# A change to a kernel

A Trainium2 kernel in raw Bass for eight cores. Each change is traced through the code before it is run; then its result is given, and at the end why.

## The reference

~~~python
import math
import jax, jax.numpy as jnp
from jax import lax
import numpy as np
D_MODEL = 1024
BATCH = 16
SEQ = 2048
DEPTH = 2
CHUNK = 64
N_MIXERS = 2
N_A = (DEPTH + 1) // 2
N_B = DEPTH // 2
CONV_W = 3
CONV_GROUPS = 16
HG_EXPAND = 128
HG_HEADS = D_MODEL // HG_EXPAND
HG_DV = D_MODEL // HG_HEADS
MEM_LEN = 256
X_HEADS = 4
X_HEAD_DIM = D_MODEL // X_HEADS
D_FF = ((8 * D_MODEL // 3 + 255) // 256) * 256
EPS = 1e-6
kernel_name = "hybrid_shortconv_hgrn2_memxattn"
def rmsnorm(x, g):
    xf = x.astype(jnp.float32)
    y = xf * lax.rsqrt(jnp.mean(xf * xf, axis=-1, keepdims=True) + EPS)
    return (y * g.astype(jnp.float32)).astype(x.dtype)
def short_conv_mixer(h, w_in, w_conv, w_out):
    s = h.shape[1]
    gb, gc, u = jnp.split(h @ w_in, 3, axis=-1)
    u = gc * u
    up = jnp.pad(u, ((0, 0), (CONV_W - 1, 0), (0, 0)))
    z = sum(w_conv[j] * up[:, j:j + s] for j in range(CONV_W))
    return (gb * z) @ w_out
def _gla_chunk_step(state, inp):
    q, k, v, logg = inp
    c = q.shape[2]
    b = jnp.cumsum(logg, axis=2)
    o_inter = jnp.einsum('bhtk,bhkv->bhtv', q * jnp.exp(b), state)
    tri = jnp.tril(jnp.ones((c, c), dtype=bool))
    dec = jnp.where(tri[None, None, :, :, None],
                    b[:, :, :, None, :] - b[:, :, None, :, :], -jnp.inf)
    attn = jnp.einsum('bhtk,bhsk,bhtsk->bhts', q, k, jnp.exp(dec))
    o_intra = jnp.einsum('bhts,bhsv->bhtv', attn, v)
    b_last = b[:, :, -1:, :]
    new_state = (jnp.exp(b_last[:, :, 0, :])[..., None] * state
                 + jnp.einsum('bhsk,bhsv->bhkv', k * jnp.exp(b_last - b), v))
    return new_state, o_inter + o_intra
def hgrn2_mixer(h, w_in, w_out, g_norm, lb):
    bsz, s, _ = h.shape
    q, f, i, og = jnp.split(h @ w_in, 4, axis=-1)
    q = jax.nn.silu(q.astype(jnp.float32))
    lbf = lb.astype(jnp.float32)
    g = lbf + (1.0 - lbf) * jax.nn.sigmoid(f.astype(jnp.float32))
    k = 1.0 - g
    logg = jnp.log(g)
    nc = s // CHUNK
    def to_chunks(t, d):
        return t.astype(jnp.float32).reshape(bsz, nc, CHUNK, HG_HEADS, d).transpose(1, 0, 3, 2, 4)
    xs = (to_chunks(q, HG_EXPAND), to_chunks(k, HG_EXPAND), to_chunks(i, HG_DV), to_chunks(logg, HG_EXPAND))
    s0 = jnp.zeros((bsz, HG_HEADS, HG_EXPAND, HG_DV), jnp.float32)
    _, o = lax.scan(_gla_chunk_step, s0, xs)
    o = o.transpose(1, 0, 3, 2, 4).reshape(bsz, s, HG_HEADS, HG_DV)
    o = rmsnorm(o, g_norm.reshape(HG_HEADS, HG_DV))
    o = o.reshape(bsz, s, D_MODEL).astype(h.dtype) * jax.nn.silu(og)
    return o @ w_out
def memory_cross_attn(h, mem_n, w_q, w_kv, w_o):
    bsz, s, _ = h.shape
    q = (h @ w_q).reshape(bsz, s, X_HEADS, X_HEAD_DIM)
    k, v = jnp.split(mem_n @ w_kv, 2, axis=-1)
    k = k.reshape(bsz, -1, X_HEADS, X_HEAD_DIM)
    v = v.reshape(bsz, -1, X_HEADS, X_HEAD_DIM)
    sc = jnp.einsum('bshd,bmhd->bhsm', q.astype(jnp.float32), k.astype(jnp.float32)) * (X_HEAD_DIM ** -0.5)
    p = jax.nn.softmax(sc, axis=-1).astype(h.dtype)
    o = jnp.einsum('bhsm,bmhd->bshd', p, v).reshape(bsz, s, D_MODEL)
    return o @ w_o
def swiglu(h, w_in, w_out):
    a, b = jnp.split(h @ w_in, 2, axis=-1)
    return (jax.nn.silu(a) * b) @ w_out
def setup_inputs(seed: int = 0) -> dict:
    key = jax.random.key(seed)
    ks = jax.random.split(key, 24)
    d = D_MODEL
    def w(k, shape, fan_in):
        return jax.random.normal(k, shape, jnp.float32) * fan_in ** -0.5
    def gain(k, shape):
        return 1.0 + 0.02 * jax.random.normal(k, shape, jnp.float32)
    return {
        "x": jax.random.normal(ks[0], (BATCH, SEQ, d), jnp.float32),
        "mem": jax.random.normal(ks[1], (BATCH, MEM_LEN, d), jnp.float32),
        "norm_mix": gain(ks[2], (DEPTH, d)),
        "conv_w_in": w(ks[3], (N_A, d, 3 * d), d),
        "conv_w": w(ks[4], (N_A, CONV_W, d), CONV_W),
        "conv_w_out": w(ks[5], (N_A, d, d), d),
        "hgrn_w_in": w(ks[6], (N_B, d, 4 * d), d),
        "hgrn_w_out": w(ks[7], (N_B, d, d), d),
        "hgrn_norm": gain(ks[8], (N_B, d)),
        "hgrn_lb": 0.5 * jax.random.normal(ks[9], (DEPTH, d), jnp.float32),
        "norm_xattn": gain(ks[10], (DEPTH, d)),
        "norm_mem": gain(ks[11], (DEPTH, d)),
        "xattn_w_q": w(ks[12], (DEPTH, d, d), d),
        "xattn_w_kv": w(ks[13], (DEPTH, d, 2 * d), d),
        "xattn_w_o": w(ks[14], (DEPTH, d, d), d),
        "norm_ffn": gain(ks[15], (DEPTH, d)),
        "ffn_w_in": w(ks[16], (DEPTH, d, 2 * D_FF), d),
        "ffn_w_out": w(ks[17], (DEPTH, D_FF, d), D_FF),
        "final_norm": gain(ks[18], (d,)),
    }
def reference(x, mem, norm_mix, conv_w_in, conv_w, conv_w_out, hgrn_w_in, hgrn_w_out, hgrn_norm, hgrn_lb,
              norm_xattn, norm_mem, xattn_w_q, xattn_w_kv, xattn_w_o, norm_ffn, ffn_w_in, ffn_w_out, final_norm):
    lb_all = jnp.cumsum(jax.nn.softmax(hgrn_lb.astype(jnp.float32), axis=0), axis=0)
    lb_all = lb_all - lb_all[0:1]
    for i in range(DEPTH):
        h = rmsnorm(x, norm_mix[i])
        if i % N_MIXERS == 0:
            j = i // N_MIXERS
            y = short_conv_mixer(h, conv_w_in[j], conv_w[j], conv_w_out[j])
        else:
            j = i // N_MIXERS
            y = hgrn2_mixer(h, hgrn_w_in[j], hgrn_w_out[j], hgrn_norm[j], lb_all[i])
        x = x + y
        h = rmsnorm(x, norm_xattn[i])
        x = x + memory_cross_attn(h, rmsnorm(mem, norm_mem[i]), xattn_w_q[i], xattn_w_kv[i], xattn_w_o[i])
        h = rmsnorm(x, norm_ffn[i])
        x = x + swiglu(h, ffn_w_in[i], ffn_w_out[i])
    return rmsnorm(x, final_norm)
~~~

## The kernel

This version passes the check below. Parts that the changes do not touch are left out, as marked.

~~~python
import numpy as np
from contextlib import ExitStack
import concourse.bass as bass
import concourse.mybir as mybir
from concourse.bass_utils import run_bass_kernel_spmd
F32 = mybir.dt.float32
BF16 = mybir.dt.bfloat16
ALU = mybir.AluOpType
AF = mybir.ActivationFunctionType
D = 1024
DFF = 2816
MEM = 256
EPS = 1e-6
NSLOT = 4
EPOCH = 4096
ENGINES = ("pe", "act", "dve", "pool", "sp")
class Op:
    __slots__ = ("eng", "fn", "reads", "writes", "dma", "idx", "waits", "signal", "count", "semkey")
    def __init__(self, eng, fn, reads, writes, dma):
        self.eng = eng
        self.fn = fn
        self.reads = tuple(reads)
        self.writes = tuple(writes)
        self.dma = dma
        self.waits = {}
        self.signal = False
        self.count = 0
        self.semkey = None
class Prog:
    def __init__(self):
        self.ops = []
    def add(self, eng, fn, reads=(), writes=(), dma=None):
        op = Op(eng, fn, reads, writes, dma)
        op.idx = len(self.ops)
        self.ops.append(op)
        return op
    def pe(self, fn, reads=(), writes=()):
        return self.add("pe", fn, reads, writes)
    def act(self, fn, reads=(), writes=()):
        return self.add("act", fn, reads, writes)
    def dve(self, fn, reads=(), writes=()):
        return self.add("dve", fn, reads, writes)
    def pool(self, fn, reads=(), writes=()):
        return self.add("pool", fn, reads, writes)
    def dma(self, q, stream, fn, reads=(), writes=()):
        return self.add(q, fn, reads, writes, dma=stream)
    def analyze(self, force_signal=()):
# ... lines 48 to 50 left out
        for op in self.ops:
# ... lines 52 to 64 left out
            for d in deps:
                a = self.ops[d]
                if a.dma is not None:
                    nd.append(d)
                    continue
                if op.dma is None and a.eng == op.eng and a.eng == "pe":
                    continue
                if d > best.get(a.eng, -1):
# ... lines 73 to 87 left out
        for op in self.ops:
            if not op.signal:
                continue
            if op.dma is not None:
                key = ("dma", op.dma)
                cnt[key] = cnt.get(key, 0) + 16
                op.count = cnt[key]
            else:
                r = raw.get(op.eng, 0)
                key = ("eng", op.eng, r // EPOCH)
# ... lines 98 to 119 left out
    def emit(self, sems, block, final_waits=()):
        per = {e: [o for o in self.ops if o.eng == e] for e in ENGINES}
        def run(name):
            def body(eng):
                for op in per[name]:
                    for k, v in op.waits.items():
                        eng.wait_ge(sems[k], v)
                    ins = op.fn(eng)
                    if op.signal:
                        ins.then_inc(sems[op.semkey], 16 if op.dma is not None else 1)
                if name == "sp":
                    for k, v in final_waits:
                        eng.wait_ge(sems[k], v)
            return body
# ... lines 134 to 138 left out
FFN_GROUPS = ((0, 8), (8, 8), (16, 6))
def layer_pieces(l):
    out = []
    if l % 2 == 0:
# ... lines 143 to 146 left out
        for p in range(2):
            out.append(("out", ("conv", p, 8), [("conv_w_out", j, 0, 8, p * 512, 512, 0)]))
    else:
        j = l // 2
        for p in range(4):
# ... lines 152 to 175 left out
def all_pieces():
    res = []
    for l in range(2):
        res.append(layer_pieces(l))
    return res
# ... lines 181 to 195 left out
def _fm(v):
    return np.asarray(v, np.float32).reshape(8, 128).T
CST_COLS = {}
def pack_consts(inputs):
    cols = []
    off = [0]
    def put(name, arr):
        CST_COLS[name] = (off[0], arr.shape[1])
        off[0] += arr.shape[1]
        cols.append(arr)
# ... lines 206 to 211 left out
    put("gn", _fm(inputs["hgrn_norm"][0]))
    for jj in range(3):
        put("cw%d" % jj, _fm(inputs["conv_w"][0][jj]))
    for jj in range(2):
        put("lb%d" % jj, _fm(inputs["hgrn_lb"][jj]))
    return np.ascontiguousarray(np.concatenate(cols, axis=1))
def const_tables():
    s = np.arange(128)
    tri = (s[:, None] <= s[None, :]).astype(np.float32)
    ident = np.eye(128, dtype=np.float32)
    return np.ascontiguousarray(np.concatenate([ident, tri], axis=1))
def build_program(S, NSEQ, nsub=6, final=True):
    NT = S // 512
    NL = S // 128
# ... lines 226 to 232 left out
    xd = nc.dram_tensor("xT", [NSEQ, D, S], F32, kind="ExternalInput").ap()
    md = nc.dram_tensor("memT", [NSEQ, D, MEM], F32, kind="ExternalInput").ap()
    wpd = nc.dram_tensor("wp", [npieces, 128, 8 * 512], F32, kind="ExternalInput").ap()
    cstd = nc.dram_tensor("cst", [128, ncst], F32, kind="ExternalInput").ap()
    ctabd = nc.dram_tensor("ctab", [128, 256], F32, kind="ExternalInput").ap()
    od = nc.dram_tensor("outT", [NSEQ, D, S], F32, kind="ExternalOutput").ap()
    P = Prog()
    es = ExitStack()
    sb = lambda name, shape, dt: es.enter_context(nc.sbuf_tensor(name, shape, dt))
    xT = sb("xT_sb", [128, 8, S], F32)
    hT = sb("hT_sb", [128, 8, S], BF16)
    aT = sb("aT_sb", [128, 8, S], BF16)
    slots = [sb("slot%d" % i, [128, 8, 512], BF16) for i in range(NSLOT)]
    NF, NB = 11, 12
    big = sb("F_sb", [128, NF, 512], F32)
# ... lines 248 to 275 left out
    psb = [es.enter_context(nc.psum_tensor("ps%d" % i, [128, 512], F32)) for i in range(8)]
    ps_state = {"n": 0}
    ps_state["ring"] = list(range(8))
    def nps():
        r = ps_state["ring"]
        b = r[ps_state["n"] % len(r)]
        ps_state["n"] += 1
        return b
    def cc(name, c=None):
        o, n = CST_COLS[name]
        if c is None:
            return cst[:, o:o + n]
        return cst[:, o + c:o + c + 1]
    P.dma("sp", "cst0", lambda e: e.dma_start(out=cst[:], in_=cstd), writes=["cst"])
    P.dma("sp", "cst1", lambda e: e.dma_start(out=ctab, in_=ctabd), writes=[("F", 10)])
    P.dve(lambda e: e.tensor_copy(out=identb[:], in_=ctab[:, 0:128]), reads=[("F", 10)], writes=["identb"])
    P.dve(lambda e: e.tensor_copy(out=maskb[:], in_=ctab[:, 128:256]), reads=[("F", 10)], writes=["maskb"])
# ... lines 293 to 303 left out
    def xtok(c, tt):
        return ("x", c, tt)
    def htok(tt):
        return ("h", tt)
    def atok(c, tt):
        return ("a", c, tt)
    def norm_squares(src_fn, N, reads, btmps, cs):
        for c in cs:
            bi = btmps[c % len(btmps)]
            P.act(lambda e, c=c, bi=bi: e.activation(out=Bp[bi][:, 0:N], in_=src_fn(c), func=AF.Square),
                  reads=[reads(c)], writes=[("B", bi)])
    def norm_sums(pb, N, btmps, cs):
        for c in cs:
            bi = btmps[c % len(btmps)]
            P.pe(lambda e, c=c, bi=bi: e.matmul(psb[pb][:, 0:N], lhsT=onesb[:], rhs=Bp[bi][:, 0:N],
                                                start=(c == 0), stop=(c == 7)),
                 reads=[("B", bi), "onesb"], writes=[("ps", pb)])
    def norm_root(N, ftmp, pb):
        P.act(lambda e: e.activation(out=Fp[ftmp][:, 0:N], in_=psb[pb][:, 0:N], func=AF.Ln,
                                     bias=EPS, scale=1.0 / D),
              reads=[("ps", pb)], writes=[("F", ftmp)])
        P.act(lambda e: e.activation(out=Fp[ftmp][:, 0:N], in_=Fp[ftmp][:, 0:N], func=AF.Exp, scale=-0.5),
              reads=[("F", ftmp)], writes=[("F", ftmp)])
    def norm_apply(src_fn, g_name, N, reads, out_fn, out_writes, ftmp, cs):
        for c in cs:
            P.dve(lambda e, c=c: e.scalar_tensor_tensor(out=out_fn(c), in0=src_fn(c), scalar=cc(g_name, c),
                                                        in1=Fp[ftmp][:, 0:N], op0=ALU.mult, op1=ALU.mult),
                  reads=[reads(c), ("F", ftmp), "cst"], writes=[out_writes(c)])
    def norm_scale(src_fn, g_name, N, reads, out_fn, out_writes, ftmp, pb):
        norm_root(N, ftmp, pb)
        norm_apply(src_fn, g_name, N, reads, out_fn, out_writes, ftmp, range(8))
    def norm_tile(src_fn, g_name, N, reads, out_fn, out_writes, ftmp, btmps):
        pb = nps()
        n = len(btmps)
        for c0 in range(0, 8, n):
            cs = range(c0, min(8, c0 + n))
            norm_squares(src_fn, N, reads, btmps, cs)
            norm_sums(pb, N, btmps, cs)
        norm_scale(src_fn, g_name, N, reads, out_fn, out_writes, ftmp, pb)
    pending = []
    def flush():
        while pending:
            pending.pop(0)()
    def norm_late(src_fn, g_name, N, reads, out_fn, out_writes, ftmp, after=None):
        btmps = list(range(8))
        norm_squares(src_fn, N, reads, btmps, range(8))
        def rest():
            pb = nps()
            norm_sums(pb, N, btmps, range(8))
            norm_scale(src_fn, g_name, N, reads, out_fn, out_writes, ftmp, pb)
            if after is not None:
                after()
        pending.append(rest)
    def out_stage(slot, stok, info, after_tile=None):
        _, p, nkc = info
        for tt in range(NT):
            ts = slice(tt * 512, (tt + 1) * 512)
            for mo in range(4):
                pb = nps()
                ca = p * 4 + mo
                for kc in range(nkc):
                    P.pe(lambda e, kc=kc, mo=mo, pb=pb, ts=ts: e.matmul(
                        psb[pb][:], lhsT=slot[:, kc, mo * 128:(mo + 1) * 128], rhs=aT[:, kc, ts],
                        start=(kc == 0), stop=(kc == nkc - 1)),
                        reads=[stok, atok(kc, tt)], writes=[("ps", pb)])
                P.dve(lambda e, ca=ca, pb=pb, ts=ts: e.tensor_tensor(out=xT[:, ca, ts], in0=psb[pb][:],
                                                                     in1=xT[:, ca, ts], op=ALU.add),
                      reads=[("ps", pb), xtok(ca, tt)], writes=[xtok(ca, tt)])
            if after_tile is not None:
                after_tile(tt)
    def norm_args(g_name, tt):
        ts = slice(tt * 512, (tt + 1) * 512)
        return (lambda c: xT[:, c, ts], g_name, 512, lambda c: xtok(c, tt), lambda c: hT[:, c, ts], lambda c: htok(tt))
    def norm_one(g_name, tt, late=None):
        args = norm_args(g_name, tt)
        if late is None:
            norm_tile(*args, ftmp=9 + tt % 2, btmps=list(range(8)))
        else:
            norm_late(*args, ftmp=late)
    def lagged(g_name, late):
        def hook(tt):
            if tt >= 1:
                norm_one(g_name, tt - 1)
            if tt == NT - 1:
                norm_one(g_name, tt, late)
        return hook
    vstate = {"n": 0}
    def conv_in(slot, stok, m, tts):
        for tt in tts:
            ts = slice(tt * 512, (tt + 1) * 512)
# ... lines 394 to 396 left out
            if tt == 0:
                P.pool(lambda e, vb=vb: e.memset(vb[:, 0:2], 0.0), writes=[vtk])
            else:
                P.pool(lambda e, vb=vb: e.tensor_copy(out=vb[:, 0:2], in_=car[:, m, :]), reads=[("car", m)], writes=[vtk])
            pbs = []
            for sec in range(3):
                pb = nps()
                pbs.append(pb)
                for kc in range(8):
                    P.pe(lambda e, kc=kc, sec=sec, pb=pb, ts=ts: e.matmul(
                        psb[pb][:], lhsT=slot[:, kc, sec * 128:(sec + 1) * 128], rhs=hT[:, kc, ts],
                        start=(kc == 0), stop=(kc == 7)),
                        reads=[stok, htok(tt)], writes=[("ps", pb)])
            pgb, pgc, pu = pbs
            fu, fz = 2 + (tt % 2), 4 + (tt % 2)
# ... lines 412 to 419 left out
            P.act(lambda e, vb=vb, fz=fz, m=m: e.activation(out=Fp[fz], in_=vb[:, 2:514], func=AF.Copy,
                                                            scale=cc("cw2", m)),
                  reads=[vtk, "cst"], writes=[("F", fz)])
            P.dve(lambda e, vb=vb, fz=fz, m=m: e.scalar_tensor_tensor(out=Fp[fz], in0=vb[:, 1:513],
# ... lines 424 to 430 left out
            P.dve(lambda e, pgb=pgb, fz=fz, m=m, ts=ts: e.tensor_tensor(out=aT[:, m, ts], in0=psb[pgb][:],
                                                                        in1=Fp[fz], op=ALU.mult),
                  reads=[("ps", pgb), ("F", fz)], writes=[atok(m, tt)])
    def conv_stage(take, free, after):
        held = [take() for _ in range(4)]
        k = 0
        for tts in ((0, 1), (2,), (3,)):
            for m in range(4):
                for tt in tts:
                    conv_in(*held[m], m, (tt,))
                    if k in after:
                        after[k]()
                    k += 1
                if tts == (3,):
                    free()
        for m in range(4, 8):
            conv_in(*take(), m, range(NT))
            free()
    def ffn_in(slot, stok, lc0):
        for tt in range(NT):
            if tt == 1:
                flush()
            ts = slice(tt * 512, (tt + 1) * 512)
            for l2 in range(2):
                pa, pbk = nps(), nps()
                for (pb, co) in ((pa, l2 * 128), (pbk, 256 + l2 * 128)):
                    for kc in range(8):
                        P.pe(lambda e, kc=kc, pb=pb, co=co, ts=ts: e.matmul(
                            psb[pb][:], lhsT=slot[:, kc, co:co + 128], rhs=hT[:, kc, ts],
                            start=(kc == 0), stop=(kc == 7)),
                            reads=[stok, htok(tt)], writes=[("ps", pb)])
                fs = 6 + ((2 * tt + l2) % 2)
                lc = lc0 + l2
# ... lines 464 to 468 left out
    def bfview(ap, n):
        return ap.rearrange("p a b -> p (a b)").bitcast(BF16).rearrange("p (c t) -> p c t", c=n)
    memf = big[:, 0:4, :].rearrange("p a (b t) -> p (a b) t", b=2)
    memn = bfview(big[:, 4:6, :], 8)
    kT = bfview(big[:, 6:8, :], 8)
    vT = bsm[:, 8:12, :].rearrange("p a (b t) -> p (a b) t", b=2)
    Mh = aT[:, 0:4, :].rearrange("p a (b t) -> p (a b) t", b=2)
    VW = aT[:, 4:8, :].rearrange("p a (b t) -> p (a b) t", b=2)
    PT = [bfview(big[:, 4 * i:4 * i + 4, :], 8) for i in range(2)]
    PT_tok = [[("F", 4 * i + j) for j in range(4)] for i in range(2)]
    Ex = [big[:, 8:10, :].rearrange("p a b -> p (a b)"),
          gqk[:, 0:2, :].rearrange("p a b -> p (a b)")[:, 0:2048].bitcast(F32)]
    Ex_tok = [[("F", 8), ("F", 9)], [("gq", 0), ("gq", 1)]]
    Pn = [gqk[:, 2 + i, 0:1024] for i in range(2)]
    def m_tok(c):
        return [atok(c // 2, 2 * (c % 2)), atok(c // 2, 2 * (c % 2) + 1)]
    def w_tok(j):
        return m_tok(8 + j)
    def xa_mem(seq):
        mv = md[seq].rearrange("(c p) t -> p c t", p=128)
        P.dma("sp", "mem", lambda e: e.dma_start(out=memf, in_=mv), writes=[("F", i) for i in range(4)])
    def xa_memnorm(l):
        norm_tile(lambda c: memf[:, c, :], "g_mem%d" % l, MEM, lambda c: ("F", c // 2),
                  lambda c: memn[:, c, :], lambda c: ("F", 4 + c // 4), ftmp=8, btmps=[8, 9, 10, 11])
    def copy_out(k, out, src, scale, reads, writes):
        if k % 2 == 0:
            P.act(lambda e: e.activation(out=out, in_=src, func=AF.Copy, scale=scale), reads=reads, writes=writes)
        elif scale == 1.0:
            P.dve(lambda e: e.tensor_copy(out=out, in_=src), reads=reads, writes=writes)
        else:
            P.dve(lambda e: e.tensor_scalar(out=out, in0=src, scalar1=scale, scalar2=None, op0=ALU.mult),
                  reads=reads, writes=writes)
    def xa_chan(slot, stok, p, dst, dtok, scale):
        for jj in range(2):
            pb = nps()
            for k2 in range(2):
                j = jj * 2 + k2
                for kc in range(8):
                    P.pe(lambda e, kc=kc, j=j, k2=k2, pb=pb: e.matmul(
                        psb[pb][:, k2 * 256:(k2 + 1) * 256], lhsT=slot[:, kc, j * 128:(j + 1) * 128], rhs=memn[:, kc, :],
                        start=(kc == 0 and k2 == 0), stop=(kc == 7 and k2 == 1)),
                        reads=[stok, ("F", 4), ("F", 5)], writes=[("ps", pb)])
            d0 = p * 4 + jj * 2
            copy_out(jj, dst[:, d0:d0 + 2, :].rearrange("p a b -> p (a b)"), psb[pb][:], scale, [("ps", pb)], dtok(d0))
    def xa_fold(slot, stok, p):
        for cq in range(4):
            c = p * 4 + cq
            for hp in range(2):
                pb = nps()
                for h2 in range(2):
                    h = hp * 2 + h2
                    for dd in range(2):
                        P.pe(lambda e, h=h, h2=h2, dd=dd, pb=pb, cq=cq: e.matmul(
                            psb[pb][:, h2 * 256:(h2 + 1) * 256], lhsT=slot[:, 2 * h + dd, cq * 128:(cq + 1) * 128],
                            rhs=kT[:, 2 * h + dd, :], start=(h2 == 0 and dd == 0), stop=(h2 == 1 and dd == 1)),
                            reads=[stok, ("F", 6), ("F", 7)], writes=[("ps", pb)])
                copy_out(hp, Mh[:, c, hp * 512:(hp + 1) * 512], psb[pb][:], 1.0, [("ps", pb)], m_tok(c))
    def xa_vw(slot, stok, p):
        for j in range(8):
            h, mc = j // 2, j % 2
            pb = nps()
            for dd in range(2):
                P.pe(lambda e, dd=dd, pb=pb, h=h, mc=mc: e.matmul(
                    psb[pb][:], lhsT=vT[:, 2 * h + dd, mc * 128:(mc + 1) * 128], rhs=slot[:, 2 * h + dd, :],
                    start=(dd == 0), stop=(dd == 1)),
                    reads=[stok, ("B", 8 + h)], writes=[("ps", pb)])
            copy_out(j, VW[:, j, p * 512:(p + 1) * 512], psb[pb][:], 1.0, [("ps", pb)], w_tok(j))
    def xa_stage(take, free, g_next):
        S_BANKS, T_BANKS, O_BANKS = [0, 1, 2, 3], [4, 5], [6, 7]
        ps_state["ring"] = list(range(8))
        scale = 1.0 / 16.0
        for p in range(2):
            xa_chan(*take(), p, kT, lambda d0: [("F", 6 + d0 // 4)], scale)
            free()
        for p in range(2):
            xa_fold(*take(), p)
            free()
            if p == 0:
                flush()
        NS = 4 * NT
        nout = {"n": 0}
        def scores(k):
            e_i = k % 2
            tt = k // 4
            tk = slice(k * 128, (k + 1) * 128)
            for hp in range(2):
                pb = S_BANKS[2 * e_i + hp]
                for c in range(8):
                    P.pe(lambda e, c=c, hp=hp, pb=pb: e.matmul(
                        psb[pb][:], lhsT=hT[:, c, tk], rhs=Mh[:, c, hp * 512:(hp + 1) * 512],
                        start=(c == 0), stop=(c == 7)),
                        reads=[htok(tt)] + m_tok(c), writes=[("ps", pb)])
            for hp in range(2):
                pb = S_BANKS[2 * e_i + hp]
                P.dve(lambda e, hp=hp, pb=pb: e.tensor_reduce(
                    out=xmx[e_i][:, 2 * hp:2 * hp + 2], in_=psb[pb][:].rearrange("p (h t) -> p h t", h=2),
                    axis=mybir.AxisListType.X, op=ALU.max, negate=True),
                    reads=[("ps", pb)], writes=[("xmx", e_i, hp)])
                for h2 in range(2):
                    h = 2 * hp + h2
                    P.act(lambda e, h=h, h2=h2, pb=pb: e.activation(
                        out=Ex[e_i][:, h * 256:(h + 1) * 256], in_=psb[pb][:, h2 * 256:(h2 + 1) * 256], func=AF.Exp,
                        bias=xmx[e_i][:, h:h + 1], scale=1.0, accum_out=xden[e_i][:, h:h + 1]),
                        reads=[("ps", pb), ("xmx", e_i, hp)], writes=Ex_tok[e_i] + [("xden", e_i)])
        def normalise(k):
            e_i = k % 2
            P.dve(lambda e: e.reciprocal(out=xden[e_i][:], in_=xden[e_i][:]), reads=[("xden", e_i)],
                  writes=[("xden", e_i)])
            rb = xden[e_i][:].unsqueeze(2).to_broadcast([128, 4, 256])
            P.pool(lambda e: e.tensor_tensor(out=Pn[e_i].rearrange("p (h t) -> p h t", h=4),
                                             in0=Ex[e_i].rearrange("p (h t) -> p h t", h=4), in1=rb, op=ALU.mult),
                   reads=Ex_tok[e_i] + [("xden", e_i)], writes=[("gk", e_i)])
        def turn(k):
            e_i, tt, s_ = k % 2, k // 4, k % 4
            pb = T_BANKS[k % 2]
            pv = psb[pb][:].bitcast(BF16)
            for j in range(8):
                P.pe(lambda e, j=j: e.transpose(pv[:, j * 128:(j + 1) * 128], Pn[e_i][:, j * 128:(j + 1) * 128], identb[:]),
                     reads=[("gk", e_i), "identb"], writes=[("ps", pb)])
            P.act(lambda e: e.activation(out=PT[tt % 2][:, :, s_ * 128:(s_ + 1) * 128],
                                         in_=pv[:, 0:1024].rearrange("p (j t) -> p j t", j=8), func=AF.Copy),
                  reads=[("ps", pb)], writes=PT_tok[tt % 2])
        def emit_out(tt, q):
            ts = slice(tt * 512, (tt + 1) * 512)
            for ca in (2 * q, 2 * q + 1):
                pb = O_BANKS[nout["n"] % 2]
                nout["n"] += 1
                for j in range(8):
                    P.pe(lambda e, j=j, ca=ca, pb=pb: e.matmul(
                        psb[pb][:], lhsT=VW[:, j, ca * 128:(ca + 1) * 128], rhs=PT[tt % 2][:, j, :],
                        start=(j == 0), stop=(j == 7)),
                        reads=PT_tok[tt % 2] + w_tok(j), writes=[("ps", pb)])
                P.dve(lambda e, ca=ca, pb=pb: e.tensor_tensor(out=xT[:, ca, ts], in0=psb[pb][:], in1=xT[:, ca, ts],
                                                              op=ALU.add),
                      reads=[("ps", pb), xtok(ca, tt)], writes=[xtok(ca, tt)])
            a = norm_args(g_next, tt)
            norm_squares(a[0], 512, a[3], list(range(8)), (2 * q, 2 * q + 1))
        LAG = 2
        for k in range(NS + LAG + 4):
            if k < NS:
                scores(k)
            if 2 <= k < 6:
                ps_state["ring"] = O_BANKS
                if k < 4:
                    xa_chan(*take(), k - 2, vT, lambda d0: [("B", 8 + d0 // 2)], 1.0)
                else:
                    xa_vw(*take(), k - 4)
                free()
            n = k - 4 - LAG
            m = n - 4
            if m >= 0:
                tt = m // 4
                a = norm_args(g_next, tt)
                if m % 4 == 0:
                    pb = T_BANKS[k % 2] if k >= NS + LAG else T_BANKS[(k + 1) % 2]
                    norm_sums(pb, 512, list(range(8)), range(8))
                    norm_root(512, 10, pb)
                norm_apply(*a, 10, (2 * (m % 4), 2 * (m % 4) + 1))
            if n >= 0:
                emit_out(n // 4, n % 4)
            if LAG - 1 <= k < NS + LAG - 1:
                normalise(k - LAG + 1)
            if LAG <= k < NS + LAG:
                turn(k - LAG)
        ps_state["ring"] = list(range(8))
        def rest():
            a = norm_args(g_next, NT - 1)
            pb = nps()
            norm_sums(pb, 512, list(range(8)), range(8))
            norm_scale(*a, 9, pb)
        pending.append(rest)
    def gla_stage(take, free):
        ps_state["ring"] = [0, 1, 2]
        for i in range(2):
            P.dve(lambda e, i=i: e.memset(gat[i], 0.0), writes=[("B", 8 + i)])
        XF = bsm[:, 10:12, :].rearrange("p a b -> p (a b)").bitcast(F32)
        TH = ((0, 1), (2, 3))
        LB, EM = (4, 5), (6, 7)
        SQ = ((8, 9), (10, 11))
# ... lines 648 to 650 left out
        def F(i):
            return XF if i == 11 else big[:, i, :]
        def ft(*ix):
            out = []
            for i in ix:
                out.extend([("B", 10), ("B", 11)] if i == 11 else [("F", i)])
            return out
        def pss():
            b = 3 + small["n"] % 2
            small["n"] += 1
            return b
        def pair(ix):
            return big[:, ix[0]:ix[0] + 2, :]
        def heads(ap):
            return ap.rearrange("p (h t) -> p h t", h=2)
        def fm_block(u, s, col):
            p, tt = units[u]
            slot, stk = wts[p][s]
            ts = slice(tt * 512, (tt + 1) * 512)
            pb = nps()
            for kc in range(8):
                P.pe(lambda e, kc=kc: e.matmul(psb[pb][:], lhsT=slot[:, kc, col:col + 128], rhs=hT[:, kc, ts],
                                               start=(kc == 0), stop=(kc == 7)),
                     reads=[stk, htok(tt)], writes=[("ps", pb)])
            return pb
        fbank = {}
        def d_f(u, h):
            fbank[h] = fm_block(u, 0, 256 + h * 128)
        def e_f(u, h):
            t, pb = TH[u % 2][h], fbank[h]
            P.act(lambda e: e.activation(out=F(t), in_=psb[pb][:], func=AF.Tanh, scale=0.5),
                  reads=[("ps", pb)], writes=ft(t))
        def d_q(u, h):
            t = SQ[u % 2][h]
            pb = fm_block(u, 0, h * 128)
            P.act(lambda e: e.activation(out=F(t), in_=psb[pb][:], func=AF.Silu),
                  reads=[("ps", pb)], writes=ft(t))
        def d_og(u, h):
            p, tt = units[u]
            ca = 2 * p + h
            pb = fm_block(u, 1, 256 + h * 128)
            P.act(lambda e: e.activation(out=aT[:, ca, tt * 512:(tt + 1) * 512], in_=psb[pb][:], func=AF.Silu),
                  reads=[("ps", pb)], writes=[atok(ca, tt)])
        def d_i(u, i):
            p, tt = units[u]
            par = u % 2
            slot, stk = wts[p][1]
            pb = nps()
            for t2 in range(2):
                tk = slice(tt * 512 + (2 * i + t2) * 128, tt * 512 + (2 * i + t2 + 1) * 128)
                for kc in range(8):
                    P.pe(lambda e, kc=kc, t2=t2, tk=tk: e.matmul(
                        psb[pb][:, t2 * 256:(t2 + 1) * 256], lhsT=hT[:, kc, tk], rhs=slot[:, kc, 0:256],
                        start=(kc == 0 and t2 == 0), stop=(kc == 7 and t2 == 1)),
                        reads=[stk, htok(tt)], writes=[("ps", pb)])
            P.dve(lambda e: e.tensor_copy(out=gv[par][:, i, :], in_=psb[pb][:]),
                  reads=[("ps", pb)], writes=[("B", 2 + 2 * par + i)])
        def logs(u):
            p, tt = units[u]
            for h in range(2):
                hd = 2 * p + h
                P.act(lambda e, h=h, hd=hd: e.activation(out=F(LB[h]), in_=F(TH[u % 2][h]), func=AF.Ln,
                                                         scale=half[:, hd:hd + 1], bias=hbias[:, hd:hd + 1]),
                      reads=ft(TH[u % 2][h]) + ["half", "hbias"], writes=ft(LB[h]))
        def scan(u, h):
            P.dve(lambda e: e.tensor_tensor_scan(out=F(LB[h]), data0=F(LB[h]),
                                                 data1=zcol[:, 0:1].to_broadcast([128, 512]), initial=0.0,
                                                 op0=ALU.add, op1=ALU.add),
                  reads=ft(LB[h]) + ["zcol"], writes=ft(LB[h]))
        def centre(u):
# ... lines 721 to 728 left out
            if tt > 0:
                P.pool(lambda e: e.tensor_tensor(out=gdm[g][:, :, 0], in0=gbm[g][:, :, 0], in1=gcar[:], op=ALU.add),
                      reads=[("gbm", g), "gcar"], writes=[("gdm", g)])
            else:
                P.pool(lambda e: e.memset(gdm[g][:, :, 0], 0.0), writes=[("gdm", g)])
            P.pool(lambda e: e.tensor_tensor(out=gcar[:], in0=lb[:, :, 511], in1=gbm[g][:, :, 3], op=ALU.subtract),
                  reads=ft(*LB) + [("gbm", g)], writes=["gcar"])
        def shift(u):
            g = u % 3
            lb = pair(LB)
            bb = gbm[g][:].rearrange("p h c -> p (h c)").unsqueeze(2).to_broadcast([128, 8, 128])
            lbv = lb.rearrange("p h (c t) -> p (h c) t", c=4)
            P.pool(lambda e: e.tensor_tensor(out=lbv, in0=lbv, in1=bb, op=ALU.subtract),
                   reads=ft(*LB) + [("gbm", g)], writes=ft(*LB))
        def powers(u):
            p, tt = units[u]
            par, g = u % 2, u % 3
            P.act(lambda e: e.activation(out=pair(EM), in_=pair(LB), func=AF.Exp, scale=-1.0),
                  reads=ft(*LB), writes=ft(*EM))
            P.dve(lambda e: e.scalar_tensor_tensor(out=gk[par], in0=pair(TH[par]), scalar=1.0, in1=pair(EM),
                                                   op0=ALU.subtract, op1=ALU.mult),
                  reads=ft(*(TH[par] + EM)), writes=[("gk", par)])
            P.act(lambda e: e.activation(out=pair(LB), in_=pair(LB), func=AF.Exp), reads=ft(*LB), writes=ft(*LB))
            P.act(lambda e: e.activation(out=gdm[g][:], in_=gdm[g][:], func=AF.Exp),
                  reads=[("gdm", g)], writes=[("gdm", g)])
        def queries(u):
            p, tt = units[u]
            par = u % 2
            for h in range(2):
                hd = 2 * p + h
                P.dve(lambda e, h=h, hd=hd: e.scalar_tensor_tensor(out=gq[par][:, h, :], in0=F(SQ[par][h]),
                                                                   scalar=nhalf[:, hd:hd + 1], in1=F(LB[h]),
                                                                   op0=ALU.mult, op1=ALU.mult),
                      reads=ft(SQ[par][h], LB[h]) + ["nhalf"], writes=[("gq", par)])
        def decay(u, c):
            g = u % 3
            dd = gdm[g][:, :, c].unsqueeze(2).to_broadcast([128, 2, 128])
            P.dve(lambda e: e.tensor_tensor(out=heads(gTb[:, c, :]), in0=heads(gU[:]), in1=dd, op=ALU.mult),
                  reads=["gU", ("gdm", g)], writes=[("gTb", c)])
            P.pool(lambda e: e.tensor_tensor(out=heads(gT[:]), in0=heads(gU[:]), in1=dd, op=ALU.mult),
                   reads=["gU", ("gdm", g)], writes=["gT"])
        obank = {}
        def gain(u, c):
            o, pb = (c % 2) * 256, obank[c // 2]
            P.dve(lambda e: e.tensor_tensor(out=gU[:], in0=psb[pb][:, o:o + 256], in1=gT[:], op=ALU.add),
                  reads=[("ps", pb), "gT"], writes=["gU"])
# ... lines 775 to 806 left out
        def outer(u, i):
            par = u % 2
            pb = obank[i] = 5 if i == 0 else pss()
            for c2 in range(2):
                c = 2 * i + c2
                for h in range(2):
                    j = c2 * 2 + h
                    P.pe(lambda e, j=j, c=c, h=h: e.matmul(
                        psb[pb][:, j * 128:(j + 1) * 128], lhsT=gkt[:, c * 2 + h, :],
                        rhs=gv[par][:, c // 2, (c % 2) * 256 + h * 128:(c % 2) * 256 + (h + 1) * 128],
                        start=(j == 0), stop=(j == 3)),
                        reads=[("B", 6), ("B", 7), ("B", 2 + 2 * par + c // 2)], writes=[("ps", pb)])
        def reads_out(u, c):
            par, tt = u % 2, units[u][1]
            i, c2 = c // 2, c % 2
            po = 6 + i
            first = (tt == 0 and c == 0)
            for h in range(2):
                j = h * 2 + c2
                P.pe(lambda e, j=j, h=h: e.matmul(
                    psb[po][:, j * 128:(j + 1) * 128],
                    lhsT=gv[par][:, i, c2 * 256 + h * 128:c2 * 256 + (h + 1) * 128],
                    rhs=gat[i][:, j, :], start=(c2 == 0 and h == 0), stop=False),
                    reads=[("B", 2 + 2 * par + i), ("B", 8 + i)], writes=[("ps", po)])
            if first:
                return
            for h in range(2):
                j = h * 2 + c2
                P.pe(lambda e, j=j, h=h: e.matmul(
                    psb[po][:, j * 128:(j + 1) * 128], lhsT=gTb[:, c, h * 128:(h + 1) * 128],
                    rhs=gq[par][:, h, c * 128:(c + 1) * 128], start=False, stop=(c2 == 1 and h == 1)),
                    reads=[("gTb", c), ("gq", par)], writes=[("ps", po)])
        def square(i):
            P.act(lambda e: e.activation(out=Bp[i], in_=psb[6 + i][:], func=AF.Square),
                  reads=[("ps", 6 + i)], writes=[("B", i)])
        ssb = {}
        def sumsq(i):
            ssb[i] = pq = pss()
            P.pe(lambda e: e.matmul(psb[pq][:], lhsT=onesb[:], rhs=Bp[i], start=True, stop=True),
                 reads=[("B", i), "onesb"], writes=[("ps", pq)])
        def close(u, i):
            p, tt = units[u]
            r, pq = EM[i], ssb[i]
            P.act(lambda e: e.activation(out=F(r), in_=psb[pq][:], func=AF.Ln, bias=EPS, scale=1.0 / 128.0),
                  reads=[("ps", pq)], writes=ft(r))
            P.act(lambda e: e.activation(out=F(r), in_=F(r), func=AF.Exp, scale=-0.5), reads=ft(r), writes=ft(r))
            tk = slice(tt * 512 + i * 256, tt * 512 + (i + 1) * 256)
            P.pool(lambda e: e.tensor_tensor(out=heads(F(r)), in0=aT[:, 2 * p:2 * p + 2, tk], in1=heads(F(r)), op=ALU.mult),
                   reads=[atok(2 * p, tt), atok(2 * p + 1, tt)] + ft(r), writes=ft(r))
        def finish(u, i):
            p, tt = units[u]
            r = EM[i]
            tk = slice(tt * 512 + i * 256, tt * 512 + (i + 1) * 256)
            for h in range(2):
                P.dve(lambda e, h=h: e.scalar_tensor_tensor(out=aT[:, 2 * p + h, tk],
                                                            in0=psb[6 + i][:, h * 256:(h + 1) * 256],
                                                            scalar=cc("gn", 2 * p + h),
                                                            in1=F(r)[:, h * 256:(h + 1) * 256],
                                                            op0=ALU.mult, op1=ALU.mult),
                      reads=[("ps", 6 + i), "cst"] + ft(r), writes=[atok(2 * p + h, tt)])
        def start_state(u):
            if units[u][1] == 0:
                P.dve(lambda e: e.memset(gT[:], 0.0), writes=["gT"])
            else:
                decay(u, 0)
        NU = len(units)
        def period(n):
            def at(k):
                return k if 0 <= k < NU else None
            b, m, d, e = at(n - 1), at(n), at(n + 1), at(n + 2)
            if m is not None:
# ... lines 878 to 891 left out
            if e is not None:
                p1 = units[e][0]
                if p1 not in wts:
                    if wts:
                        free(2)
                    wts[p1] = (take(), take())
                d_f(e, 0)
            if m is not None:
# ... lines 900 to 907 left out
            if n == -2:
                flush()
            if b is not None:
                sumsq(1)
# ... lines 912 to 952 left out
        for n in range(-2, NU + 1):
            period(n)
        free(2)
        ps_state["ring"] = list(range(8))
    steps = []
    outs = []
    pidx0 = [0, len(pcs[0])]
    SUBOF = {"conv_in": 0, "gla": 0, "xa": 1, "ffn_in": 2}
# ... lines 961 to 965 left out
    def load_tile(seq, tt, reads=()):
        ts = slice(tt * 512, (tt + 1) * 512)
        P.dma("sp", "xin%d" % tt, lambda e: e.dma_start(out=xT[:, :, ts], in_=xv[seq][:, :, ts]),
              reads=list(reads), writes=[xtok(c, tt) for c in range(8)])
    def load_early(seq, tt):
        ts = slice(tt * 512, (tt + 1) * 512)
        P.dma("sp", "xe%d" % tt, lambda e: e.dma_start(out=xe[tt], in_=xv[seq][:, :, ts]), writes=xe_all[tt])
    def norm_early(tt):
        ts = slice(tt * 512, (tt + 1) * 512)
        norm_tile(lambda c: xe[tt][:, c, :], "g_mix0", 512, xe_tok[tt], lambda c: hT[:, c, ts], lambda c: htok(tt),
                  ftmp=tt % 2, btmps=list(range(8)))
    def load_first(seq):
        for c in range(8):
            P.dma("sp", "xc%d" % c, lambda e, c=c: e.dma_start(out=xT[:, c, 0:512], in_=xd[seq, c * 128:(c + 1) * 128, 0:512]),
                  writes=[xtok(c, 0)])
        load_tile(seq, 1)
        refill(reads=[xtok(0, 1)])
        for tt in range(2, NT):
            load_tile(seq, tt, reads=[("slot", 3)])
        for tt in range(2):
            norm_one("g_mix0", tt)
    for seq in range(NSEQ):
        if seq == 0:
            steps.append((None, lambda s, t: load_first(0)))
        def fin_args(tt):
            ts = slice(tt * 512, (tt + 1) * 512)
            return (lambda c: xT[:, c, ts], "g_fin", 512, lambda c: xtok(c, tt), lambda c: xT[:, c, ts],
                    lambda c: xtok(c, tt))
        def store(tt, seq=seq):
            ts = slice(tt * 512, (tt + 1) * 512)
            outs.append(P.dma("sp", "out%d" % tt, lambda e: e.dma_start(out=ov[seq][:, :, ts], in_=xT[:, :, ts]),
                              reads=[xtok(c, tt) for c in range(8)], writes=[("out", seq, tt)]))
        def fin_hook(tt, seq=seq, store=store, fin_args=fin_args):
            if tt == 0 and seq + 1 < NSEQ:
                norm_early(1)
            if tt >= 1:
                norm_tile(*fin_args(tt - 1), ftmp=tt % 2, btmps=list(range(8)))
                store(tt - 1)
            if tt == NT - 1:
                if seq + 1 < NSEQ:
                    def after():
                        store(tt)
                        for t2 in (2, 3, 0, 1):
                            load_tile(seq + 1, t2)
                    norm_late(*fin_args(tt), ftmp=10, after=after)
                else:
                    norm_tile(*fin_args(tt), ftmp=0, btmps=list(range(8)))
                    store(tt)
        def early_hook(tt):
            if tt == NT - 1:
                norm_early(0)
        subs = []
        for l in range(2):
            for j, (kind, info, _) in enumerate(pcs[l]):
                sub = SUBOF.get(kind)
                if kind == "out":
                    sub = {"conv": 0, "hgrn": 0, "xa": 1, "ffn": 2}[info[0]]
                gsub = l * 3 + sub
                if gsub >= nsub:
                    continue
                if not subs or subs[-1][0] != gsub:
                    subs.append((gsub, l, sub, []))
                subs[-1][3].append((pidx0[l] + j, kind, info))
        def gname_of(k):
            _, l, sub, _ = subs[k]
            return ["g_mix%d", "g_xa%d", "g_ffn%d"][sub] % l
        for k, (gsub, l, sub, plist) in enumerate(subs):
            last_sub = (k == len(subs) - 1)
            gpieces = []
            for ip, (pi, kind, info) in enumerate(plist):
                last = (ip == len(plist) - 1)
                if kind == "conv_in":
                    gpieces.append(pi)
                    if len(gpieces) == 8:
                        after = {0: flush, 5: (lambda: norm_one("g_mix0", 2)), 9: (lambda: norm_one("g_mix0", 3))}
                        steps.append((tuple(gpieces), lambda take, free, after=after: conv_stage(take, free, after)))
                elif kind == "out":
                    hook = None
                    if last and last_sub:
                        hook = fin_hook
                    elif last:
                        g = gname_of(k + 1)
                        hook = lagged(g, 9 if sub == 0 else 7)
                    elif sub == 0:
                        steps.append((None, lambda s, t, seq=seq: xa_mem(seq)))
                        def hook(tt, l=l):
                            if tt == NT - 1:
                                xa_memnorm(l)
                    elif last_sub and ip == len(plist) - 2 and seq + 1 < NSEQ:
                        hook = early_hook
                    steps.append((pi, lambda s, t, info=info, hook=hook: out_stage(s, t, info, hook)))
                elif kind == "ffn_in":
                    steps.append((pi, lambda s, t, lc0=info: ffn_in(s, t, lc0)))
                    if last_sub and ip + 1 < len(plist) and plist[ip + 1][1] == "out" and ip == len(plist) - 3 and seq + 1 < NSEQ:
                        steps.append((None, lambda s, t, seq=seq: (load_early(seq + 1, 0), load_early(seq + 1, 1))))
                elif kind == "xa":
                    gpieces.append(pi)
                    if len(gpieces) == 8:
                        steps.append((tuple(gpieces), lambda take, free, g=gname_of(k + 1): xa_stage(take, free, g)))
                elif kind == "gla":
                    gpieces.append(pi)
                    if len(gpieces) == 8:
                        steps.append((tuple(gpieces), gla_stage))
    order = []
    for st in steps:
        if st[0] is None:
            continue
        order.extend(st[0] if isinstance(st[0], tuple) else (st[0],))
    feed = {"issued": 0, "taken": 0, "freed": 0}
    def refill(reads=(), limit=None):
        while feed["issued"] < len(order) and feed["issued"] < (feed["freed"] + NSLOT if limit is None else limit):
            k = feed["issued"]
            pi, slot = order[k], slots[k % NSLOT]
            P.dma("pool", "w%d" % (k % NSLOT), lambda e, pi=pi, slot=slot: e.dma_start(
                out=slot[:].rearrange("p a b -> p (a b)"), in_=wpd[pi]), reads=list(reads), writes=[("slot", k % NSLOT)])
            feed["issued"] += 1
    def take():
        k = feed["taken"]
        feed["taken"] += 1
        return slots[k % NSLOT], ("slot", k % NSLOT)
    def free(n=1):
        feed["freed"] += n
        refill()
    refill(limit=1)
    for st in steps:
        if st[0] is None:
            st[1](None, None)
        elif isinstance(st[0], tuple):
            st[1](take, free)
        else:
            st[1](*take())
            free()
    P.analyze(force_signal=outs)
    sems = {k: es.enter_context(nc.semaphore("s_" + "_".join(str(x) for x in k))) for k in P.semkeys}
# ... lines 1100 to 1104 left out
_CACHE = {}
def kernel(**inputs):
    inputs = {k: np.asarray(v) for k, v in inputs.items()}
    x = inputs["x"]
    B, S, _ = x.shape
# ... lines 1110 to 1127 left out
~~~

## The check

Each version is built for the chip and then run in the instruction-level simulator with its race detector on. The run must end, and the outputs must be finite and agree with the reference within bounds. A version can fail by a data race, a semaphore race, a deadlock, NaN or inf, wrong values, a read of memory that it has not written, or a refusal by the build. The simulator fills memory that was never written with NaN and refuses most reads of bytes that still belong to an earlier tile.

## Change 1, to the kernel above

~~~diff
--- before.py
+++ after.py
@@ -341,19 +341,22 @@
             norm_sums(pb, N, btmps, cs)
         norm_scale(src_fn, g_name, N, reads, out_fn, out_writes, ftmp, pb)
     pending = []
-    def flush():
-        while pending:
+    def flush(n=None):
+        while pending and n != 0:
             pending.pop(0)()
+            n = None if n is None else n - 1
     def norm_late(src_fn, g_name, N, reads, out_fn, out_writes, ftmp, after=None):
         btmps = list(range(8))
         norm_squares(src_fn, N, reads, btmps, range(8))
-        def rest():
+        def sums():
             pb = nps()
             norm_sums(pb, N, btmps, range(8))
-            norm_scale(src_fn, g_name, N, reads, out_fn, out_writes, ftmp, pb)
-            if after is not None:
-                after()
-        pending.append(rest)
+            norm_root(N, ftmp, pb)
+        pending.append(sums)
+        for q in range(4):
+            pending.append(lambda q=q: norm_apply(src_fn, g_name, N, reads, out_fn, out_writes, ftmp, (2 * q, 2 * q + 1)))
+        if after is not None:
+            pending.append(after)
     def out_stage(slot, stok, info, after_tile=None):
         _, p, nkc = info
         for tt in range(NT):
@@ -498,7 +501,7 @@
         else:
             P.dve(lambda e: e.tensor_scalar(out=out, in0=src, scalar1=scale, scalar2=None, op0=ALU.mult),
                   reads=reads, writes=writes)
-    def xa_chan(slot, stok, p, dst, dtok, scale):
+    def xa_chan(slot, stok, p, dst, dtok, scale, alt):
         for jj in range(2):
             pb = nps()
             for k2 in range(2):
@@ -509,7 +512,7 @@
                         start=(kc == 0 and k2 == 0), stop=(kc == 7 and k2 == 1)),
                         reads=[stok, ("F", 4), ("F", 5)], writes=[("ps", pb)])
             d0 = p * 4 + jj * 2
-            copy_out(jj, dst[:, d0:d0 + 2, :].rearrange("p a b -> p (a b)"), psb[pb][:], scale, [("ps", pb)], dtok(d0))
+            copy_out(jj * alt, dst[:, d0:d0 + 2, :].rearrange("p a b -> p (a b)"), psb[pb][:], scale, [("ps", pb)], dtok(d0))
     def xa_fold(slot, stok, p):
         for cq in range(4):
             c = p * 4 + cq
@@ -522,7 +525,7 @@
                             psb[pb][:, h2 * 256:(h2 + 1) * 256], lhsT=slot[:, 2 * h + dd, cq * 128:(cq + 1) * 128],
                             rhs=kT[:, 2 * h + dd, :], start=(h2 == 0 and dd == 0), stop=(h2 == 1 and dd == 1)),
                             reads=[stok, ("F", 6), ("F", 7)], writes=[("ps", pb)])
-                copy_out(hp, Mh[:, c, hp * 512:(hp + 1) * 512], psb[pb][:], 1.0, [("ps", pb)], m_tok(c))
+                copy_out(0, Mh[:, c, hp * 512:(hp + 1) * 512], psb[pb][:], 1.0, [("ps", pb)], m_tok(c))
     def xa_vw(slot, stok, p):
         for j in range(8):
             h, mc = j // 2, j % 2
@@ -533,21 +536,21 @@
                     start=(dd == 0), stop=(dd == 1)),
                     reads=[stok, ("B", 8 + h)], writes=[("ps", pb)])
             copy_out(j, VW[:, j, p * 512:(p + 1) * 512], psb[pb][:], 1.0, [("ps", pb)], w_tok(j))
+            if j % 2 == 1:
+                yield
     def xa_stage(take, free, g_next):
         S_BANKS, T_BANKS, O_BANKS = [0, 1, 2, 3], [4, 5], [6, 7]
         ps_state["ring"] = list(range(8))
         scale = 1.0 / 16.0
         for p in range(2):
-            xa_chan(*take(), p, kT, lambda d0: [("F", 6 + d0 // 4)], scale)
+            xa_chan(*take(), p, kT, lambda d0: [("F", 6 + d0 // 4)], scale, 0)
             free()
         for p in range(2):
             xa_fold(*take(), p)
             free()
-            if p == 0:
-                flush()
         NS = 4 * NT
         nout = {"n": 0}
-        def scores(k):
+        def scores(k, between=None):
             e_i = k % 2
             tt = k // 4
             tk = slice(k * 128, (k + 1) * 128)
@@ -558,6 +561,8 @@
                         psb[pb][:], lhsT=hT[:, c, tk], rhs=Mh[:, c, hp * 512:(hp + 1) * 512],
                         start=(c == 0), stop=(c == 7)),
                         reads=[htok(tt)] + m_tok(c), writes=[("ps", pb)])
+                    if between is not None and c % 4 == 3:
+                        next(between)
             for hp in range(2):
                 pb = S_BANKS[2 * e_i + hp]
                 P.dve(lambda e, hp=hp, pb=pb: e.tensor_reduce(
@@ -606,13 +611,17 @@
         LAG = 2
         for k in range(NS + LAG + 4):
             if k < NS:
-                scores(k)
-            if 2 <= k < 6:
                 ps_state["ring"] = O_BANKS
-                if k < 4:
-                    xa_chan(*take(), k - 2, vT, lambda d0: [("B", 8 + d0 // 2)], 1.0)
-                else:
-                    xa_vw(*take(), k - 4)
+                vw = xa_vw(*take(), k - 4) if 4 <= k < 6 else None
+                scores(k, vw)
+                if vw is not None:
+                    free()
+            if 1 <= k < 6:
+                ps_state["ring"] = T_BANKS
+                flush(1)
+            if 2 <= k < 4:
+                ps_state["ring"] = O_BANKS
+                xa_chan(*take(), k - 2, vT, lambda d0: [("B", 8 + d0 // 2)], 1.0, 1)
                 free()
             n = k - 4 - LAG
             m = n - 4
~~~

### Trace

1. The hunks in order.
 - `flush(n=None)` can now pop a limited number of closures.
 - `norm_late` queues five closures (sums plus `norm_root`, then four `norm_apply` pairs) and optionally `after`. They touch Bp[0..7], one PSUM bank, Fp[ftmp], hT or xT.
 - `xa_chan` gains `alt`, which picks the copy engine.
 - `xa_fold` copies always on ACT.
 - `xa_vw` becomes a generator that yields after j = 1, 3, 5, 7.
 - `xa_stage` passes alt 0 for kT and loses the full `flush()` after fold p = 0.
 - `scores` takes `between` and calls `next` after c = 3 and c = 7.
 - The k loop runs `xa_vw` inside `scores` at k = 4, 5 on banks 6, 7, and `flush(1)` at k = 1..5 on banks 4, 5. `xa_chan` for vT stays at k = 2, 3 with alt 1.

2. `flush`. With n None the loop test is always true, and n stays None, so the list drains as before. With n = 1 one closure runs, then n = 0 stops the loop. The full drains in `ffn_in`, in `period(-2)` and in the conv stage (`after = {0: flush, ...}`) still take everything, with `after` last. A store therefore still follows all four applies. The default `q=q` binds each pair, so (0,1), (2,3), (4,5), (6,7) cover the eight chunks.

3. Does the generator run out or stop short? `scores` has two hp values and two c hits each, so four `next` calls. `xa_vw` yields four times, the last after j = 7. No StopIteration arises and all eight VW blocks are emitted. `take()` is evaluated when the generator is made, `free()` follows the scores, and slot order stays kT, kT, fold, fold, vT, vT, vw, vw.

4. PSUM banks. At k = 4 the scores accumulate in banks 0 and 1 while `xa_vw` uses 6 and 7. The Trainium skill's PSUM page states that `first_mm` clears bits only in the bank of its own output, so groups in different banks interleave safely. `emit_out` first uses banks 6, 7 at k = 6. The deferred sums at k = 1 take bank 4 or 5, and `turn` first writes those at k = 2, with a ("ps", b) token on each side. No two open groups share a bank.

5. Copies. `copy_out(0, ...)` takes the ACT branch: a Copy activation with scale 1/16 or 1.0, PSUM in, bf16 SBUF out. ScalarE reads PSUM, and the same branch was already used for even jj and hp. Legal.

6. Do the squares survive until k = 1? `norm_late` writes Bp[0..7] in the preceding out stage. Before k = 1 come the kT and fold work (F 6, 7 and Mh) and scores(0), scores(1). None writes B 0..7; `xa_memnorm` used 8..11 and ran earlier, and the stage's own `norm_squares` start in `emit_out` at k = 6. The inputs of the sums are intact.

7. Does the rstd buffer survive from k = 1 to k = 5? The hook feeding xa is `lagged(g, 9 if sub == 0 else 7)`. For the conv and hgrn out stages sub is 0, so ftmp = 9, and the queued `norm_root` writes `Fp[9]` with token ("F", 9). `Ex` is `[big[:, 8:10, :]..., gqk...]` with `Ex_tok[0] = [("F", 8), ("F", 9)]`. The line defining Fp is left out; the tokens and gla's `F(i)` returning `big[:, i, :]` under ("F", i) identify row 9 as the shared row. Columns 512..1023 of Ex[0], which hold heads 2 and 3, are that row.

8. Emission by hand.
 - k = 0: scores(0) writes Ex[0], exps of subtile 0, all four heads.
 - k = 1: scores(1) writes Ex[1]. `flush(1)` runs sums and `norm_root(512, 9, pb)`, so Ln and Exp overwrite F9. Only afterwards does `if LAG - 1 <= k` emit `normalise(0)`, which reads Ex[0] on the pool engine. Heads 2 and 3 of subtile 0 are now rstd of tile 3 instead of exps, multiplied by reciprocals of the true sums.
 - k = 2: scores(2) rewrites Ex[0], F9 included, and then `flush(1)` runs `norm_apply` for chunks 0, 1. Its in1 is `Fp[9][:, 0:512]`, now exp(score − max) of heads 2, 3 for subtile 2.
 - k = 3: chunks 2, 3 use the same exps.
 - k = 4: scores(4) rewrites F9 and chunks 4, 5 use those.
 - k = 5: chunks 6, 7 likewise.
 No hT chunk of tile 3 gets its rstd. The removed `flush()` sat in the fold loop, before scores(0), where F9 still had no other use.

9. Could it be a race or a hang instead? Every access above names ("F", 9): root writes it, scores writes Ex_tok[0], normalise and apply read it. The analysis takes dependences from reads and writes in emission order, part of `analyze` being left out, so the accesses are ordered, just in the wrong program order. All waits point to earlier ops, so no cycle appears.

10. Finite? rstd is positive and finite. The exps lie in 0..1 because the bias is the negated maximum. The denominators come from `accum_out`, at least about 1 each. Nothing yields inf or NaN, and every byte read has been written.

11. Size. Subtile 0 gets weights near rstd over the sum for heads 2 and 3, no longer summing to 1; with 256 entries the total can be several times one. Tile 3, 512 of 2048 tokens, takes its attention input from scaled x with wrong per-column factors, and scores(12..15) read that. This happens in both layers and in every sequence, and the result is added into xT. The bounds are not printed, but an error of this breadth is far above bf16 rounding.

12. Weighing. Generator count, banks, copies and closure order close. The one fault is certain on every schedule: F9 has two live uses during k = 1..5, in the order the code itself emits. The forecast is finite wrong values.

Verdict before the run: it gives wrong values (chance of passing: 4 in 100).

### Result

The version gave wrong values.

~~~text
output 0 (16, 2048, 1024): relative error 9.996e-02 (under 2e-2 is asked for); farthest at (6, 23, 444): -2.0860633850097656 for 1.4060683250427246
~~~

## Trying a fix

Step 8 found it. The farthest element, (6, 23, 444), is token 23, inside subtile 0, where `norm_root(512, 9, pb)` overwrites heads 2 and 3 before `normalise(0)`; the corrupted tile 3 also feeds the 9.996e-02. The late norm needs a row free during k = 1..5.

~~~diff
--- before.py
+++ after.py
@@ -1055,5 +1055,5 @@
                     elif last:
                         g = gname_of(k + 1)
-                        hook = lagged(g, 9 if sub == 0 else 7)
+                        hook = lagged(g, 10 if sub == 0 else 7)
                     elif sub == 0:
                         steps.append((None, lambda s, t, seq=seq: xa_mem(seq)))
~~~

Row 10 lies outside memf, memn, kT, both PT buffers and Ex[0]. Its next use in the stage is `norm_root(512, 10, pb)` at k = 10, after the last deferred apply at k = 5; its earlier use, the norm of tile 1, is complete in emission order. Five closures meet five flushes, and scores(12) reads tile 3 later. No space is added. Left-out lines are the small remaining risk, so a pass is likely. Chance of passing: 95 in 100.

The patched version passed the check.

The pass confirms that row 9 was the fault: only the row number moved, and the five deferred closures stayed at k = 1 to 5. It does not test each hunk of the change alone, and the patched version was not run on a chip. The patch cures the fault, changes only which row and token the late norm names, and gives up no part of the change. The row 7 hooks needed no mending for the check.

## Why change 1 failed

The rule comes from the code: tokens order accesses as they are emitted, so they cannot protect a value whose row is rewritten, in emission order, before its last reader. Before the change, the full `flush()` after fold p = 0 ended row 9's scratch use before `scores(0)` first wrote `Ex[0]`. A chip would compute the same wrong values.

The trace in hindsight. The forecast was right. Step 8 decided it, on the row overlap found in step 7; recounted, the closures run at k = 1 to 5, `normalise(0)` is emitted at k = 1 after the flush, and `Ex[0]` is rewritten at k = 2 and 4. Step 7 inferred the layout of `Fp` from tokens and step 9 leaned on the partly left out `analyze`. The runs settle both doubts as far as the check goes: the failing version gave finite wrong values, and the patched version, which moves only the row number, passed. Token 23 of the farthest element lies in subtile 0, which fits step 8's account of `normalise(0)`; one element says nothing of the damage to tile 3. No second fault showed.

To carry over. When deferred work is moved later into a loop, list every scratch row it holds between its first and last closure and check each against the buffers that loop rewrites or has still to read, views under another name included; declared tokens give an order, not the right one.
